# A change to a kernel

A Trainium2 kernel in raw Bass. Each change is traced through the code before it is run; then its result is given, and at the end why.

## The inputs

From the reference program:

~~~python
D_MODEL = 1024
BATCH = 1
SEQ = 256
DEPTH = 1
D_MIX = D_MODEL
ATTN_WIDTH = D_MIX // 2
CONV_WIDTH = D_MIX - ATTN_WIDTH
N_HEADS = 8
HEAD_DIM = ATTN_WIDTH // N_HEADS
CONV_KERNEL = 31
MOBA_BLOCK = 256
MOBA_TOPK = 3
Q_CHUNK = 64
ROPE_THETA = 10000.0
D_FF = -(-8 * D_MODEL // (3 * 256)) * 256
EPS = 1e-6
D_IN = 3 * ATTN_WIDTH + 2 * CONV_WIDTH
DEPTH_2 = 2
CHUNK = 64
HEAD_DIM_2 = 64
D_FF_2 = 2816
Q_BLOCK = 128
DSA_Q_BLOCK = 32
A_HEADS = D_MODEL // (4 * HEAD_DIM_2)
A_VDIM = 2 * HEAD_DIM_2
B_HEADS = D_MODEL // (2 * HEAD_DIM_2)
IDX_HEADS = 8
IDX_DIM = 32
TOPK_MAX = 256
C_HEADS = D_MODEL // HEAD_DIM_2
C_LEFT_CHUNKS = 8
MAX_REL = 256
REL_TABLE = MAX_REL + CHUNK
MIX_WIDTH = A_HEADS * A_VDIM + B_HEADS * HEAD_DIM_2
EVEN_SIZES = (2 * A_HEADS * HEAD_DIM_2, 2 * A_HEADS * HEAD_DIM_2, A_HEADS * A_VDIM,
              B_HEADS * HEAD_DIM_2, B_HEADS * HEAD_DIM_2, B_HEADS * HEAD_DIM_2,
              IDX_HEADS * IDX_DIM, IDX_DIM, IDX_HEADS)
def setup_inputs(seed=0):
    out = dict(first_inputs(seed))
    for name, value in second_inputs(seed + 1).items():
        if name != "x":
            out[name + "_2"] = value
    return out
def setup_inputs(seed=0):
    import zlib
    import numpy as np
    out = dict(_drawn_inputs(seed))
    spreads = {}
    factors = {'q_norm_g': 7.378,
     'k_norm_g': 6.8,
     'even_subln_2': 64.0,
     'odd_rel_bias_2': 4.661,
     'glu_b': 2.872,
     'conv_ln_g': 3.061,
     'norm2_g': 3.788,
     'norm_g_2': 3.266}
    for name, (base, spread) in spreads.items():
        noise = np.random.default_rng([zlib.crc32(name.encode()), seed]).standard_normal(out[name].shape)
        drawn = base * np.exp(spread * noise) if base else spread * noise
        out[name] = __import__('jax').numpy.asarray(drawn.astype(out[name].dtype))
    for name, factor in factors.items():
        out[name] = (out[name] * factor).astype(out[name].dtype)
    return out
~~~

## The kernel

This version passes the check below. Parts that the changes do not touch are left out, as marked.

~~~python
import math
from contextlib import ExitStack
import numpy as np
import concourse.bass as bass
from concourse import mybir
F32 = mybir.dt.float32
F32R = mybir.dt.float32r
ALU = mybir.AluOpType
ACT = mybir.ActivationFunctionType
AX = mybir.AxisListType
P = 128
S = 256
T = S // P
D = 1024
KT = D // P
# ... lines 16 to 21 stand in the diff
SLOTS = 6
LEAD = SLOTS - 1
TAPS = 31
# ... lines 25 to 30 left out
def host_tables():
    def rope(dim):
# ... lines 33 to 46 left out
def build(nc, a, out, phases):
    stack = ExitStack()
    with stack:
        def sb(name, shape, dt=F32):
            return stack.enter_context(nc.sbuf_tensor(name, shape, dt))
        def sem(name):
            return stack.enter_context(nc.semaphore(name))
        raw = sb("raw", [P, RAWS, UNIT])
        w_hi = sb("w_hi", [P, SLOTS, UNIT], F32R)
        w_lo = sb("w_lo", [P, SLOTS, UNIT], F32R)
        x_sb = sb("x_sb", [P, T, D])
        t_both = sb("t_both", [P, KT, 2, S], F32R)
        t_hi, t_lo = t_both[:, :, 0, :], t_both[:, :, 1, :]
# ... lines 60 to 67 left out
        rope = sb("rope", [P, T, 192])
# ... lines 69 to 74 left out
        psum = stack.enter_context(nc.psum_tensor("psum", [P, 8, 512], F32))
        bank = [psum[:, i, :] for i in range(8)]
        def wv(at, *shape):
            n = int(np.prod(shape))
            v = ws[:, at:at + n]
            if len(shape) == 1:
                return v
            names = "abcd"[:len(shape)]
            return v.rearrange(f"p ({' '.join(names)}) -> p {' '.join(names)}",
                               **{c: s for c, s in zip(names, shape)})
# ... lines 85 to 107 left out
        for ph in phases:
            if ph["kind"] != "mix":
                continue
            if ph["which"] == "first":
# ... lines 112 to 125 left out
                val = lambda i: (w, 2 * HW + UC * i, UC, ("v", v[:, :, UC * i:UC * (i + 1)]))
# ... lines 127 to 129 left out
            elif ph["which"] == "even":
                bq, bk, aq, ak = (wv(2560 + 1024 * i, 4, S) for i in range(4))
                av, bv = wv(6656, T, HW), wv(7680, T, HW)
                iq, ik = wv(8704, 2, S), wv(9216, S)
# ... lines 134 to 138 left out
                V["L"] = attention_plan(
                    16, lambda h: heads64((aq, bq)[h // 8], h % 8), lambda h: heads64((ak, bk)[h // 8], h % 8),
                    lambda h, kt: (av[:, kt, 128 * (h // 2):128 * (h // 2) + 128] if h < 8
                                   else bv[:, kt, 64 * h - 512:64 * h - 512 + wide4(h)]),
# ... lines 143 to 145 left out
                                  else table_mask(sel[:, 0:128], sel[:, 128:384]))(h, t), h0)
                V["L"].update(qz=(wv(2304, S), wv(9872, S)), q2=lambda h: (aq, bq)[h // 8][:, h % 8 // 2, :],
                              k2=lambda h: (ak, bk)[h // 8][:, h % 8 // 2, :], z0=0)
# ... lines 149 to 161 stand in the diff
                bias = wv(8448, 4, 256)
                V = dict(bias=bias, q=q, k=k, o=[wv(2304 + 512 * g, T, 256) for g in range(4)])
                def reversed_bias(h, t):
                    n = P * (t + 1)
                    b = bias[:, h % 4, 0:n]
                    return bass.AP(b.tensor, b.offset + n - 1, [list(b.ap[0]), [-1, n]])
                V["L"] = attention_plan(16, lambda h: heads64(q, h), lambda h: heads64(k, h),
                                        lambda h, kt: v[:, kt, 64 * h:64 * h + wide4(h)],
                                        lambda h, t: bank[6 + h // 4 % 2][:, 256 * t + 64 * (h % 4):256 * t + 64 * (h % 4) + wide4(h)],
                                        reversed_bias, h0, bias=True)
# ... lines 172 to 178 stand in the diff
        raw_in = [sem(f"raw_in{i}") for i in range(RAWS)]
        half_in = sem("half_in")
        half_hi = sem("half_hi")
# ... lines 182 to 193 left out
        spread_ok = sem("spread_ok")
        halves_out = sem("halves_out")
        diff_ok = sem("diff_ok")
# ... lines 197 to 202 stand in the diff
        x_ready = sem("x_ready")
        sq_done = sem("sq_done")
        ms_ready = sem("ms_ready")
# ... lines 206 to 226 left out
        bank_free = [sem(f"bank_free{i}") for i in range(4)]
        roped = sem("roped")
        rope_T = sem("rope_T")
        rope_kept = sem("rope_kept")
# ... lines 231 to 256 left out
        idx_added = sem("idx_added")
        bias_in = [sem(f"bias_in{i}") for i in range(4)]
        bias_set = sem("bias_set")
# ... lines 260 to 265 stand in the diff
        for ph in phases:
            ph["n0"] = n_units
            if ph["kind"] == "ffn":
                ph["f"] = n_ffn
                n_ffn += 1
# ... lines 271 to 283 stand in the diff
            ph["after"] = n_units
            ph["lo0"] = n_lo
            if ph.get("take") in ("add", "post"):
                ph["x0"] = n_x
                n_x += 2 * T
            n_lo += {"edge": 2 * T * (ph.get("g") is not None), "ffn": 0, "mix": 4}[ph["kind"]]
            n_rstd += {"edge": T * (ph.get("take") == "post") + T * (ph.get("g") is not None), "ffn": 0,
# ... lines 291 to 293 left out
        for ph, following in zip(phases, phases[1:]):
# ... lines 295 to 300 left out
        GLU_B, DW_B, LN_G, LN_B = 0, 8, 12, 16
        PARTS = CHUNKS + 1
        WIDE = CHUNKS - 3
        def col_src(w, c0, nc_=UC):
            return w.rearrange("(k p) n -> p k n", p=P)[:, :, bass.ds(c0, nc_)]
        def row_src(w, r0):
            return w[bass.ds(r0, UC), :].rearrange("(r p) n -> p r n", p=P)
        def raw_view(n, w, by_rows=False):
            v = raw[:, n % RAWS, 0:KT * w]
            return v.rearrange("p (r n) -> p r n", r=2) if by_rows else v.rearrange("p (k n) -> p k n", k=KT)
# ... lines 311 to 316 stand in the diff
            g, kind, c = i // 4, i % 2, i % 4 // 2
            return ph["n0"] + 4 + 2 * g + kind, 2 * (g % 2) + kind, g, kind, c
        ACT_CT, ACT_PE, DVE_PE = 1, 3, 2
        SINGLES = 11
# ... lines 321 to 327 left out
        def _(sp):
            def load(n, src, width=UC, by_rows=False, turn=0):
                if n >= RAWS:
                    sp.wait_ge(lo_done, n - RAWS + 1 + SLOTS * turn)
                sp.dma_start(raw_view(n, width, by_rows), src).then_inc(raw_in[n % RAWS], 16)
            for t in range(T):
                sp.dma_start(x_sb[:, t, :], a["x"][0, t * P:(t + 1) * P, :]).then_inc(x_in[t], 16)
            for ph in phases:
                n = ph["n0"]
                if ph["kind"] == "mix":
                    for w, c0, width, _ in ph["units"]:
                        if n == 0:
                            src = col_src(w, c0)
                            sp.dma_start(raw_view(0, UC)[:, 0:KT // 2, :], src[:, 0:KT // 2, :]).then_inc(half_in, 16)
                            sp.dma_start(raw_view(0, UC)[:, KT // 2:KT, :], src[:, KT // 2:KT, :]).then_inc(raw_in[0], 16)
# ... lines 343 to 348 left out
                elif ph["kind"] == "ffn":
                    load(n, col_src(ph["wg"], 0))
                    load(n + 1, col_src(ph["wu"], 0))
                    with sp.Fori(0, CHUNKS // 2) as i:
                        for j in range(2):
                            m = n + 2 + 3 * j
                            c0 = i * (2 * UC) + (1 + j) * UC
# ... lines 356 to 361 left out
        def _(act):
# ... lines 363 to 366 left out
            cur = [0]
# ... lines 368 to 373 left out
            def split_to(n):
                while cur[0] < min(n, N_UNITS):
                    split_hi(cur[0], widths.get(cur[0], UC))
                    cur[0] += 1
# ... lines 378 to 456 left out
            def ffn(ph):
                n0, c0 = ph["n0"], PARTS * ph["f"]
# ... lines 459 to 479 left out
                def last_silu(t):
# ... lines 481 to 484 left out
                    ts = slice(t * UC, (t + 1) * UC)
                    nc.scalar.activation(f_s[:, 0, ts], bank[4 + t][:, 0:UC], ACT.Silu).then_inc(silu_done, 1)
# ... lines 487 to 510 left out
                last_hi(1)
            def keep_rope(role, b):
                r = nx(rope_T) - 1
# ... lines 514 to 524 stand in the diff
            def keep_pt(L, h):
                act.wait_ge(pt_done, L["h0"] + h + 1)
                if h >= 2:
# ... lines 528 to 537 left out
            def mix_first(ph):
                V, n0, units = ph["views"], ph["n0"], ph["units"]
                L = V["L"]
                made = [0]
                def gate(j):
                    act.wait_ge(unit_used, n0 + j + 1)
                    b, i = ph["bank"][j], units[j][3][1]
                    for c in range(2):
                        ct = 2 * i + c
                        ins = nc.scalar.activation(V["sig"][:, ct, :], bank[b][:, c * S:(c + 1) * S], ACT.Sigmoid,
                                                   bias=p_col[:, GLU_B + 4 + ct:GLU_B + 5 + ct])
                    ins.then_inc(bank_free[b], 1)
                def taps(n):
                    for tap in range(made[0], made[0] + n):
                        for i, ct in enumerate((ACT_CT, ACT_PE)):
                            at = tap - i * SINGLES
                            if at < 0:
                                continue
                            src, w = V["hpad"][:, ct, at:at + S], tap_col[:, 4 * at + ct:4 * at + ct + 1]
                            if at == 0:
                                act.wait_ge(bank_free[1], ph["left"][1 + 2 * i])
                                ins = nc.scalar.activation(V["acc"][:, ct, :], src, ACT.Identity, scale=w, bias=p_col[:, DW_B + ct:DW_B + ct + 1])
                            else:
                                if tap > 2 and i == 0:
                                    act.wait_ge(tap_added, tap - 2)
                                ins = nc.scalar.activation(V["product"][:, tap % 2, i, :], src, ACT.Copy, scale=w)
# ... lines 564 to 738 left out
            def group_hi(g, b):
# ... lines 740 to 742 left out
                else:
                    nc.scalar.activation(t_hi[:, 2 * g:2 * g + 2, :], bank[b].rearrange("p (a s) -> p a s", a=2), ACT.Copy).then_inc(t_hi_ok, 1)
            def mix_odd(ph):
# ... lines 746 to 754 stand in the diff
                        act.wait_ge(unit_used, n + 1)
                    else:
                        act.wait_ge(first_half_done, 2 * g + kind + 1)
                    nc.scalar.activation(V["qk"[kind]][:, 2 * g + c, :], bank[b][:, c * S:(c + 1) * S], ACT.Copy,
# ... lines 759 to 776 left out
            act.dma_start(g_line, phases[0]["g"].unsqueeze(0)).then_inc(line_in, 16)
# ... lines 778 to 788 left out
        def _(pool):
# ... lines 790 to 823 left out
            for ph in phases:
# ... lines 825 to 836 left out
                elif ph["kind"] == "mix" and ph["which"] == "first":
# ... lines 838 to 852 left out
                    def build(n):
                        cols = tap_col.rearrange("p (k c) -> p k c", c=4)
                        for p in range(built[0], built[0] + n):
# ... lines 856 to 858 left out
                            shape = [P, hi - lo, P]
# ... lines 860 to 886 left out
                elif ph["kind"] == "mix" and ph["which"] == "even":
                    V, L, r0 = ph["views"], ph["views"]["L"], ph["r0"]
                    pool.wait_ge(rope_kept, r0 + 2)
                    for j in range(2, 4):
# ... lines 891 to 897 stand in the diff
                        if h == 12:
                            inv_root(st[:, 36:40])
                        if h == 13:
                            pool.wait_ge(rope_T, r0 + 10)
                            next_rows(True)
                elif ph["kind"] == "mix":
# ... lines 904 to 906 left out
                    for h in range(18):
# ... lines 908 to 915 left out
                        for half in range(2):
                            n = 256 - 64 * (1 - half)
                            pool.dma_start(bias[64 * half:64 * half + 64, h % 4, 256 - n:256],
                                           bass.AP(row.tensor, row.offset, [[1, 64], [1, n]])).then_inc(bias_in[h % 4], 16)
        @block.tensor
        def _(pe):
# ... lines 922 to 925 left out
            def three(o, lh, ll, rh, rl, start, stop):
                nc.tensor.matmul(o, lh, rh, start=start, stop=False)
                nc.tensor.matmul(o, lh, rl, start=False, stop=False)
                return nc.tensor.matmul(o, ll, rh, start=False, stop=stop)
# ... lines 930 to 954 left out
            def low_weights_last(out, ts, wh, wl):
                for k in range(KT):
                    tile_ready(0, k)
                    nc.tensor.matmul(out, t_hi[:, k, ts], wh(k), start=k == 0, stop=False)
                    nc.tensor.matmul(out, t_lo[:, k, ts], wh(k), start=False, stop=False)
                return lambda: [nc.tensor.matmul(out, t_hi[:, k, ts], wl(k), start=False, stop=k == KT - 1) for k in range(KT)]
            def first_tile_pair(n, b):
                pe.wait_ge(hi_done, n + 2)
                finish = low_weights_last(bank[b][:, :], slice(0, P), lambda k: pair_cols(w_hi, n, k), lambda k: pair_cols(w_lo, n, k))
                pe.wait_ge(lo_done, n + 2)
                finish()
            def first_tile(n, b, at):
                pe.wait_ge(hi_done, n + 1)
                wh, wl = w_cols(n)
                finish = low_weights_last(bank[b][:, at:at + UC], slice(0, P), lambda k: wh[:, k, :], lambda k: wl[:, k, :])
                pe.wait_ge(lo_done, n + 1)
                finish()
            def by_tokens_tile(n, b, t, width=UC, at=None):
                pe.wait_ge(lo_done, n + 1)
                wh, wl = w_cols(n, width)
                ts = slice(t * P, (t + 1) * P)
                at = t * UC if at is None else at
                for k in range(KT):
                    tile_ready(t, k)
                    mm = three(bank[b][:, at:at + width], t_hi[:, k, ts], t_lo[:, k, ts], wh[:, k, :], wl[:, k, :], k == 0, k == KT - 1)
                return mm
            def by_channels_wide(n, b, turn=0):
                pe.wait_ge(lo_done, n + 1 + turn * SLOTS)
                wh, wl = w_cols(n)
                for c in range(2):
                    o, cs = bank[b + c], slice(c * P, (c + 1) * P)
                    for k in range(KT):
                        mm = nc.tensor.matmul(o[:, :], wh[:, k, cs], t_both[:, k, :, :].rearrange("p a s -> p (a s)"),
                                              start=k == 0, stop=k == KT - 1)
                        if k == 0:
# ... lines 990 to 1009 stand in the diff
                for h in range(2):
                    for r in range(2):
                        mm = three(bank[2 * t + h][:, :], lh(r, t), ll(r, t), wh[:, r, h * 512:(h + 1) * 512],
                                   wl[:, r, h * 512:(h + 1) * 512], False, r == 1)
                    mm.then_inc(unit_used if h else last_half, 1)
            def by_rows(n, lh, ll, first=False, last=False, turn=0, tiles=range(T), rs=range(2)):
                pe.wait_ge(lo_done, n + 1 + turn * SLOTS)
# ... lines 1017 to 1024 left out
                elif T - 1 in tiles:
                    mm.then_inc(unit_used, 1)
                elif last:
                    mm.then_inc(summed0, 1)
            def edge(ph):
# ... lines 1030 to 1051 left out
            def turn_x(ph, t):
                if ph["g"] is None:
                    return
                for k in range(KT):
                    if k % 4 == 0:
                        pe.wait_ge(xn_ready, nx(xn_ready))
                    mm = nc.tensor.transpose(bank[ph["xb"][t] + k // 4][:, (k % 4) * P:(k % 4 + 1) * P],
                                             xn[:, t, k * P:(k + 1) * P], ident[:, :])
                    if k % 4 == 3:
                        mm.then_inc(x_T, 1)
            def ffn(ph):
                n0, c0 = ph["n0"], PARTS * ph["f"]
# ... lines 1064 to 1096 left out
                by_tokens_pair(n0, 5, 1).then_inc(unit_used, 2)
                by_tokens_pair(n0 + 2, 7, 1, lambda: turn_f(0, 0)).then_inc(unit_used, 2)
# ... lines 1099 to 1110 left out
                for t in range(T):
                    by_tokens_pair(n0 + 3 * last - 1, 4 + t, t).then_inc(unit_used if t else half_used, 2 if t else 1)
# ... lines 1113 to 1115 left out
                    if t:
                        turn_x(ph["next"], 0)
                    down(n0 + 3 * last + 2, last, last + t, last=True, tiles=(t,), halves=t and ph["next"]["g"] is None)
            def turn_rope(V, role, b):
                r = nx(roped) - 1
                pe.wait_ge(roped, r + 1)
                for p in range(1 if role[0] == "tail" else 2):
                    for t in range(T):
# ... lines 1124 to 1144 stand in the diff
                q, k = L["q"](h), L["k"](h)
                if "qz" in L:
                    pe.wait_ge(qz_ok, L["z0"] + h + 1)
# ... lines 1148 to 1170 left out
            def group_rows(ph, lo0, u, t, rs=range(2)):
# ... lines 1172 to 1175 left out
                else:
                    part = lambda f: lambda r, t: f[:, 2 * u + r, t * P:(t + 1) * P]
                    hi, lo = part(t_hi), part(t_lo)
                by_rows(ph["n0"] + len(ph["units"]) + u, hi, lo, first=u == 0, last=u == 3, tiles=(t,), rs=rs)
            def mix_even(ph):
                V, n0, r0 = ph["views"], ph["n0"], ph["r0"]
                L, units, left = V["L"], ph["units"], ph["left"]
                lo0 = seen[id(t_lo_ok)]
                def tile(u, t):
# ... lines 1185 to 1193 stand in the diff
                        pe.wait_ge(rope_kept, r0 + r - 1)
                    if r == 9:
                        pe.wait_ge(t_lo_ok, lo0 + 1)
                    turn_rope(V, units[u][3], rope_bank(r))
                def index(h):
                    if h == 0:
                        pe.wait_ge(rope_kept, r0 + 2)
                    if h < 4:
                        pe.wait_ge(ikz_first if h < 2 else ikz_ok, h % 2 + 1)
                    if h >= 2:
                        pe.wait_ge(idx_relu, h - 1)
                    q, k = V["iq"][:, h // 4, :], V["ikz"][:, h % 4, :]
                    o = bank[4 + h % 2]
                    nc.tensor.matmul(o[:, 0:128], q[:, 0:128], k[:, 0:128], start=True, stop=True)
                    nc.tensor.matmul(o[:, 128:384], q[:, 128:256], k, start=True, stop=True).then_inc(idx_done, 1)
                def scores(h):
                    if h == 0:
                        pe.wait_ge(idx_relu, 8)
                    if h % 4 == 0:
                        pe.wait_ge(rope_kept, r0 + 4 + h // 2)
# ... lines 1214 to 1216 left out
                def values(h):
                    if h % 4 == 0:
                        u = (4, 7, 10, 13)[h // 4]
                        pe.wait_ge(bank_free[ph["bank"][u]], left[u])
# ... lines 1221 to 1223 left out
                        pe.wait_ge(halves_out, 2)
                    if h == 12:
                        pe.wait_ge(t_lo_ok, lo0 + 2)
# ... lines 1227 to 1233 stand in the diff
                    tile(4 + i // 2, i % 2)
                    if i in turned_after:
                        turned(turned_after[i])
                    if i < 4:
                        index(2 * i)
                        index(2 * i + 1)
# ... lines 1240 to 1249 left out
                for u in (12, 13):
                    pe.wait_ge(bank_free[ph["bank"][u]], left[u])
# ... lines 1252 to 1265 left out
                pe.wait_ge(rope_kept, r0 + 10)
# ... lines 1267 to 1278 left out
                turn_x(ph["next"], 0)
                rows(3, 1, (1,))
                nx(t_lo_ok, 4)
# ... lines 1282 to 1288 stand in the diff
                    pe.wait_ge(lo_done, n + 1)
# ... lines 1290 to 1296 stand in the diff
                    for k in range(KT):
                        mm = three(bank[b][:, c * S:(c + 1) * S], wh[:, k, c * P:(c + 1) * P], wl[:, k, c * P:(c + 1) * P],
                                   t_hi[:, k, :], t_lo[:, k, :], k == 0, k == KT - 1)
                    mm.then_inc(unit_used if c else first_half_done, 1)
# ... lines 1301 to 1349 left out
            def mix_first(ph):
                V, n0, left = ph["views"], ph["n0"], ph["left"]
                L, units = V["L"], ph["units"]
# ... lines 1353 to 1368 left out
                def turned(u):
                    r = seen.get(id(roped), 0)
                    if r >= 1:
                        pe.wait_ge(rope_kept, r)
                    turn_rope(V, units[u][3], 7)
# ... lines 1374 to 1451 left out
        def _(dve):
# ... lines 1453 to 1457 left out
            def step(ins):
                steps[0] += 1
                ins.then_inc(dve_step, 1)
                return steps[0]
            def link(ins):
                dve.wait_ge(dve_step, step(ins))
            cur = [0]
            def split_lo(n, width=UC, turn=0):
                dve.wait_ge(hi_done, n + 1 + turn * SLOTS)
                w = KT * width
                nc.vector.tensor_tensor(w_lo[:, n % SLOTS, 0:w], raw[:, n % RAWS, 0:w], w_hi[:, n % SLOTS, 0:w].bitcast(F32),
                                        ALU.subtract).then_inc(lo_done, 1)
            def split_to(n):
# ... lines 1471 to 1477 stand in the diff
                if take == "post" and t == 0:
                    dve.wait_ge(grow_in, nx(grow_in, 16))
                ending = t and ph["g"] is None
                if t == 0:
                    dve.wait_ge(summed0, seen[id(summed0)])
                elif not ending:
                    dve.wait_ge(unit_used, ph["after"])
# ... lines 1485 to 1488 left out
                if take == "add":
                    for h in range(2):
                        hv = slice(h * 512, (h + 1) * 512)
                        nc.vector.tensor_tensor(x_sb[:, t, hv], bank[2 * t + h], x_sb[:, t, hv], ALU.add).then_inc(x_ready, 1)
                    nx(x_ready, 2)
                elif take == "post":
# ... lines 1495 to 1498 left out
                    dve.wait_ge(sq_done, nx(sq_done))
                    nc.vector.tensor_scalar(st[:, 8 + t:9 + t], st[:, 4 + 2 * t:5 + 2 * t], st[:, 5 + 2 * t:6 + 2 * t], EPS,
# ... lines 1501 to 1506 stand in the diff
                        hv = slice(h * 512, (h + 1) * 512)
                        nc.vector.scalar_tensor_tensor(out=x_sb[:, t, hv], in0=yg[:, t, hv], scalar=st[:, 8 + t:9 + t],
                                                       in1=x_sb[:, t, hv], op0=ALU.mult, op1=ALU.add).then_inc(x_ready, 1)
                    nx(x_ready, 2)
                if between:
                    between()
# ... lines 1513 to 1528 left out
            def edge_turned(ph, t):
                if ph["g"] is None:
                    return
                for half in range(2):
                    dve.wait_ge(t_hi_ok, nx(t_hi_ok))
                    ks, ts = slice(4 * half, 4 * half + 4), slice(t * P, (t + 1) * P)
                    nc.vector.tensor_tensor(t_lo[:, ks, ts], bank[ph["xb"][t] + half].rearrange("p (k s) -> p k s", k=4),
                                            t_hi[:, ks, ts].bitcast(F32), ALU.subtract).then_inc(t_lo_ok, 1)
            def input_edge(ph):
# ... lines 1538 to 1545 left out
                def turned(t, half):
                    dve.wait_ge(t_hi_ok, 2 * t + half + 1)
                    ks, ts = slice(4 * half, 4 * half + 4), slice(t * P, (t + 1) * P)
                    nc.vector.tensor_tensor(t_lo[:, ks, ts], bank[ph["xb"][t] + half].rearrange("p (k s) -> p k s", k=4),
                                            t_hi[:, ks, ts].bitcast(F32), ALU.subtract).then_inc(t_lo_ok, 1)
# ... lines 1551 to 1563 left out
                nc.vector.tensor_tensor(w_lo[:, 0, h], raw[:, 0, h], w_hi[:, 0, h].bitcast(F32), ALU.subtract).then_inc(half_lo, 1)
# ... lines 1565 to 1568 left out
            def edge(ph):
                if ph["take"] == "input":
                    input_edge(ph)
                    dve.wait_ge(half_lo, 1)
                    dve.wait_ge(hi_done, 1)
                    h = slice(UNIT // 2, UNIT)
                    nc.vector.tensor_tensor(w_lo[:, 0, h], raw[:, 0, h], w_hi[:, 0, h].bitcast(F32), ALU.subtract).then_inc(lo_done, 1)
# ... lines 1576 to 1578 left out
                if not ph["early"]:
                    edge_x(ph, 0)
                edge_turned(ph, 0)
                if ph["take"] == "add" and not ph["early"]:
                    split_to(ph["after"] + 2)
                    edge_x(ph, 1, lambda: split_to(ph["after"] + 3))
                    split_to(ph["after"] + 4)
# ... lines 1586 to 1591 stand in the diff
                edge_turned(ph, 1)
            def ffn(ph):
                n0, c0 = ph["n0"], PARTS * ph["f"]
                def chunk(c, turn=0):
# ... lines 1596 to 1604 left out
                    dve.wait_ge(silu_done, c0 + c + 1 + turn * 2)
# ... lines 1606 to 1608 left out
                    dve.wait_ge(prodhi_done, c0 + c + 1 + turn * 2)
                    nc.vector.tensor_tensor(f_lo[:, b, :], f_p[:, b, :], f_hi[:, b, :].bitcast(F32), ALU.subtract)\
                        .then_inc(prodlo_done, 1)
                def last_prod(t):
                    dve.wait_ge(silu_done, c0 + CHUNKS + t)
                    ts = slice(t * UC, (t + 1) * UC)
                    nc.vector.tensor_tensor(f_p[:, 0, ts], bank[4 + t][:, UC:2 * UC], f_s[:, 0, ts], ALU.mult).then_inc(prod_done, 1)
                def last_lo(t):
                    dve.wait_ge(prodhi_done, c0 + CHUNKS + t)
                    nc.vector.tensor_tensor(tile_of(f_lo[:, 0, :], t), bank[4 + t][:, 0:S].rearrange("p (c s) -> p c s", c=2),
                                            tile_of(f_hi[:, 0, :], t).bitcast(F32), ALU.subtract).then_inc(prodlo_done, 1)
# ... lines 1620 to 1624 left out
                def first_lo(c):
                    dve.wait_ge(prodhi_done, c0 + 1 + c)
                    nc.vector.tensor_tensor(f_lo[:, c, :], bank[4 + 2 * c][:, :], f_hi[:, c, :].bitcast(F32), ALU.subtract).then_inc(prodlo_done, 1)
# ... lines 1628 to 1644 left out
                edge_x(ph["next"], 0, late=lambda: last_prod(1))
                last_lo(1)
                split_to(n0 + 3 * CHUNKS + 3)
            def rope_parts(ph, j, tab):
                _, _, width, role = ph["units"][j]
                dim = role[1]
# ... lines 1651 to 1666 stand in the diff
                nc.vector.tensor_tensor(s_[:, :, :, hd:dim], x[:, :, :, 0:hd], sin[:, :, :, hd:dim], ALU.mult)\
                    .then_inc(bank_free[b], 1)
                dve.wait_ge(bank_free[b], ph["left"][j])
                return r, c_, s_, qr[:, r % 2, :, :].rearrange("p t (h d) -> p t h d", d=dim)
            def rope_unit(ph, j, tab):
                role = ph["units"][j][3]
                r, c_, s_, dst = rope_parts(ph, j, tab)
                if r >= 2:
                    dve.wait_ge(rope_T, r - 1)
                if role[0] == "tail":
                    four = [P, T, 4, role[1]]
                    nc.vector.tensor_tensor(dst[:, :, 0:4, :], c_.broadcast_to(four), s_.broadcast_to(four), ALU.add).then_inc(roped, 1)
                else:
                    nc.vector.tensor_tensor(dst, c_, s_, ALU.add).then_inc(roped, 1)
            def maxima(L, h):
# ... lines 1682 to 1686 left out
                for t, (lo, hi) in enumerate(((0, 128), (128, 384))):
                    c = 2 * h + t
                    ins = nc.vector.tensor_tensor_reduce(
                        out=s_buf[:, h % 2, lo:hi], in0=bank[4][:, lo:hi], in1=L["mask"](h, t), scale=-L["scale"],
                        scalar=3e38, op0=ALU.add, op1=ALU.min, accum_out=L["nmax"][:, c:c + 1])
                ins.then_inc(nmax_ok, 1)
# ... lines 1693 to 1697 left out
            def mix_first(ph):
# ... lines 1699 to 1701 left out
                at, last, parts = [0], {}, {}
                def taps(n):
                    for tap, ct in DVE_TAPS[at[0]:at[0] + n]:
                        src, w = V["hpad"][:, ct, tap:tap + S], tap_col[:, 4 * tap + ct:4 * tap + ct + 1]
                        acc = bank[2][:, ct // 2 * S:(ct // 2 + 1) * S]
                        final = (tap + 1, ct) not in DVE_TAPS
                        if tap == 0:
                            ins = nc.vector.tensor_scalar(acc, src, w, p_col[:, DW_B + ct:DW_B + ct + 1], ALU.mult, ALU.add)
                        else:
                            dve.wait_ge(dve_step, last[ct])
                            ins = nc.vector.scalar_tensor_tensor(out=V["acc"][:, ct, :] if final else acc, in0=src, scalar=w, in1=acc,
# ... lines 1713 to 1718 left out
                def glu(j):
# ... lines 1720 to 1722 left out
                    for c in range(2):
                        ct = 2 * i + c
                        ins = nc.vector.scalar_tensor_tensor(
# ... lines 1726 to 1826 left out
            def take_eight(V):
                for t, (lo, hi) in enumerate(tiles):
                    ins = nc.vector.max(out=st[:, 144 + 8 * t:152 + 8 * t], in_=V["sel"][:, lo:hi])
                link(ins)
                for t, (lo, hi) in enumerate(tiles):
                    ins = nc.vector.match_replace(out=V["sel"][:, lo:hi], in_to_replace=st[:, 144 + 8 * t:152 + 8 * t],
                                                  in_values=V["sel"][:, lo:hi], imm_value=TAKEN)
                link(ins)
            def group_out(L, g, o, b):
                rs = inverse_sums(L, 4 * g, 4 * g + 4).rearrange("p (h t) -> p t h", t=T)
                nc.vector.tensor_tensor(o.rearrange("p t (h d) -> p t h d", d=64), bank[b].rearrange("p (t h d) -> p t h d", t=T, d=64),
                                        rs.unsqueeze(3).broadcast_to([P, T, 4, 64]), ALU.mult).then_inc(o_ready, 1)
            def group_lo(g, b):
                dve.wait_ge(t_hi_ok, nx(t_hi_ok))
                if g < 2:
                    nc.vector.tensor_tensor(f_lo[:, g, :], bank[b][:, :], f_hi[:, g, :].bitcast(F32), ALU.subtract).then_inc(t_lo_ok, 1)
                else:
                    ks = slice(2 * g, 2 * g + 2)
                    nc.vector.tensor_tensor(t_lo[:, ks, :], bank[b].rearrange("p (a s) -> p a s", a=2), t_hi[:, ks, :].bitcast(F32),
                                            ALU.subtract).then_inc(t_lo_ok, 1)
            def mix_even(ph):
                V, n0 = ph["views"], ph["n0"]
                L = V["L"]
# ... lines 1850 to 1857 stand in the diff
                def halves(g):
                    rs = inverse_sums(L, 4 * g, 4 * g + 4).rearrange("p (q c t) -> p q c t", c=2, t=T)
                    link(nc.vector.tensor_scalar(rs[:, :, 1, :], rs[:, :, 1, :], st[:, 24:25], None, ALU.mult))
                    for c in range(2):
                        ins = nc.vector.tensor_tensor(
# ... lines 1863 to 1865 left out
                    ins.then_inc(halves_out, 1)
                def difference(g):
                    dve.wait_ge(halves_out, g + 1)
                    nc.vector.tensor_tensor(V["oa"][g], V["oa"][g], V["oa1"][g], ALU.subtract).then_inc(diff_ok, 1)
# ... lines 1870 to 1873 left out
                def head_scale(g):
# ... lines 1875 to 1878 left out
                    nc.vector.tensor_tensor(oa[g], oa[g], subln[:, :].unsqueeze(1).broadcast_to([P, 4, P]), ALU.mult).then_inc(o_ready, 1)
# ... lines 1880 to 1904 left out
                take(1)
                maxima(L, 3)
# ... lines 1907 to 1912 stand in the diff
                rope_of(8)
                take(1)
                maxima(L, 7)
# ... lines 1916 to 1928 stand in the diff
                maxima(L, 9)
                rope_of(11)
# ... lines 1931 to 1975 left out
            def setup():
# ... lines 1977 to 1980 left out
                for i in range(2):
                    ins = nc.vector.tensor_tensor_reduce(out=f_s[:, i, 0:64], in0=lam_in[:, 128 * i:128 * i + 64],
# ... lines 1983 to 1985 left out
                for i in range(2):
# ... lines 1987 to 1989 left out
                    ins = nc.vector.tensor_tensor(qk_rope[:, i, :, 96:128], rope[:, :, 96:128], g[:, :, 0:32], ALU.mult)
# ... lines 1991 to 2009 left out
    def edge(take, g, row=None, scale=None):
# ... lines 2011 to 2035 left out
~~~

## The check

Each version is built for the chip and then run in the instruction-level simulator with its race detector on. The run must end, and the outputs must be finite and agree with the reference within bounds. A version can fail by a data race, a semaphore race, a deadlock, NaN or inf, wrong values, a read of memory that it has not written, or a refusal by the build. The simulator fills memory that was never written with NaN and refuses most reads of bytes that still belong to an earlier tile.

## Change 1, to the kernel above

~~~diff
--- before.py
+++ after.py
@@ -16,6 +16,7 @@
 FF = 2816
 UC = 256
 UNIT = KT * UC
+IC = (UC + 40) // 2
 CHUNKS = FF // UC
 HW = 512
 RAWS = 3
@@ -149,13 +150,16 @@
                 h0 += 16
                 w = a["even_w_in_2"][0]
                 at = 3 * HW
-                turned = lambda c0, dst, i: (w, c0 + UC * i, UC, ("rope", 64, dst[:, 2 * i:2 * i + 2, :], None))
-                val = lambda c0, dst, i: (w, c0 + UC * i, UC, ("v", dst[:, :, UC * i:UC * (i + 1)]))
-                ph["units"] = [(w, 6 * HW, UC, ("rope", 32, iq, None)), (w, 6 * HW + UC, 40, ("tail", 32, ik, None)),
-                               turned(0, aq, 0), turned(HW, ak, 0), val(2 * HW, av, 0), turned(0, aq, 1), turned(HW, ak, 1), val(2 * HW, av, 1),
-                               turned(at, bq, 0), turned(at + HW, bk, 0), val(at + 2 * HW, bv, 0),
-                               turned(at, bq, 1), turned(at + HW, bk, 1), val(at + 2 * HW, bv, 1)]
-                ph["bank"] = [0, 1, 2, 3] + [j % 2 for j in range(10)]
+                b_qk, a_qk = (wv(2560 + 2048 * i, 2, 4, S) for i in range(2))
+                def turned(c0, qk, i):
+                    tile_rows = lambda t: qk[:, :, 2 * i:2 * i + 2, t * P:(t + 1) * P].rearrange("p u c s -> p c u s")
+                    return [(w, c0 + HW * t + UC * i, UC, ("rope", 64, tile_rows(t), t)) for t in range(T)]
+                val = lambda c0, dst, i: [(w, c0 + UC * i, UC, ("v", dst[:, :, UC * i:UC * (i + 1)]))]
+                ph["units"] = ([(w, 6 * HW, IC, ("rope", 32, iq, None)), (w, 6 * HW + IC, IC, ("tail", 32, ik, None))]
+                               + turned(0, a_qk, 0) + val(2 * HW, av, 0) + turned(0, a_qk, 1) + val(2 * HW, av, 1)
+                               + turned(at, b_qk, 0) + val(at + 2 * HW, bv, 0) + turned(at, b_qk, 1) + val(at + 2 * HW, bv, 1))
+                ph["bank"] = [1, 1, 0, 3] + [j % 2 for j in range(10)]
+                ph["pairs"] = [2, 5, 8, 11]
                 ph["w_out"] = a["even_w_out_2"][0]
             else:
                 q, k, v = wv(2304, 8, S), wv(4352, 8, S), wv(6400, T, D)
@@ -172,7 +176,10 @@
                 V["L"].update(qz=(wv(9472, S), wv(9728, S)), q2=lambda h, q=q: q[:, h // 2, :], k2=lambda h, k=k: k[:, h // 2, :], z0=16)
                 h0 += 16
                 w = a["odd_w_in_2"][0]
-                ph["units"] = ([(w, 2 * D + UC * i, UC, ("v", v[:, :, UC * i:UC * (i + 1)])) for i in range(4)]
+                ph["bank"] = [0, 2, 1, 3]
+                ph["pairs"] = [0, 2]
+                ph["units"] = ([(w, 2 * D + UC * i, UC, ("v", v[:, i % 2, HW * (i // 2):HW * (i // 2 + 1)].rearrange("p (a s) -> p a s", a=2)))
+                                for i in range(4)]
                                + [(w, D * kind + UC * i, UC, ("c",)) for i in range(4) for kind in range(2)])
                 ph["w_out"] = a["odd_w_out_2"][0]
             ph["views"] = V
@@ -197,6 +204,7 @@
         hi_done = sem("hi_done")
         lo_done = sem("lo_done")
         unit_used = sem("unit_used")
+        pair_half = sem("pair_half")
         consts_set = sem("consts_set")
         params_T = sem("params_T")
         params_ok = sem("params_ok")
@@ -260,6 +268,7 @@
         lam_sum = sem("lam_sum")
         lam_exp = sem("lam_exp")
         out_done = sem("out_done")
+        n_pairs = 0
         n_units = n_ffn = n_rope = n_rstd = n_lo = n_x = 0
         widths = {}
         uses = [0] * 4
@@ -271,13 +280,15 @@
                 n_units += 3 * CHUNKS
             elif ph["kind"] == "mix":
                 ph["r0"] = n_rope
+                ph["half_at"] = {j: n_pairs + i + 1 for i, j in enumerate(ph.get("pairs", []))}
+                n_pairs += len(ph["half_at"])
                 n_rope += sum(u[3][0] in ("rope", "tail") for u in ph["units"])
                 ph["left"] = []
                 for j, u in enumerate(ph["units"]):
                     widths[n_units + j] = u[2]
                     if ph["which"] == "odd" and j >= 4:
                         continue
-                    b = ph.setdefault("bank", [j % 4 for j in range(12)])[j]
+                    b = ph["bank"][j]
                     uses[b] += 1
                     ph["left"].append(uses[b])
                 n_units += len(ph["units"]) + 4
@@ -311,6 +322,8 @@
         def halves_of(b):
             v = psum[:, b:b + 2, :]
             return v[:, :, 0:S], v[:, :, S:2 * S]
+        def item_done(ph, j):
+            return (pair_half, ph["half_at"][j]) if j in ph["half_at"] else (unit_used, ph["n0"] + j + 1)
         def rope_bank(r):
             return 6 + r % 2 if r < 4 else 2 + r % 2
         def half_of(ph, i):
@@ -514,11 +527,13 @@
                 act.wait_ge(rope_T, r + 1)
                 n = S if role[0] == "tail" else 2 * S
                 src = bank[b][:, 0:n]
-                if role[0] != "tail":
+                if role[3] is not None and role[1] == 64 and len(role[2].shape) == 4:
+                    src = src.rearrange("p (c u s) -> p c u s", c=2, u=2)
+                elif role[0] != "tail":
                     src = src.rearrange("p (a s) -> p a s", a=2)
                 nc.scalar.activation(role[2], src, ACT.Copy).then_inc(rope_kept, 1)
             def keep_unit(ph, j):
-                act.wait_ge(unit_used, ph["n0"] + j + 1)
+                act.wait_ge(*item_done(ph, j))
                 b = ph["bank"][j]
                 nc.scalar.activation(ph["units"][j][3][1], bank[b][:, :].rearrange("p (a s) -> p a s", a=2), ACT.Copy)\
                     .then_inc(bank_free[b], 1)
@@ -746,9 +761,13 @@
                 V, n0 = ph["views"], ph["n0"]
                 L = V["L"]
                 split_to(n0 + 6)
-                for j in range(4):
-                    keep_unit(ph, j)
-                    split_to(n0 + 7 + j)
+                keep_unit(ph, 0)
+                keep_unit(ph, 2)
+                split_to(n0 + 7)
+                keep_unit(ph, 1)
+                split_to(n0 + 8)
+                keep_unit(ph, 3)
+                split_to(n0 + 10)
                 for i in range(16):
                     n, b, g, kind, c = half_of(ph, i)
                     if c:
@@ -891,7 +910,7 @@
                         nc.gpsimd.tensor_scalar(V["ikz"][:, j, :], V["ik"], st[:, 56 + j:57 + j], None, ALU.mult).then_inc(ikz_ok, 1)
                     for h in range(16):
                         if h % 4 == 0:
-                            pool.wait_ge(rope_kept, r0 + 3 + h // 2)
+                            pool.wait_ge(rope_kept, r0 + 4 + h // 2)
                         pad(L, h)
                         if h == 9:
                             inv_root(st[:, 32:36])
@@ -990,20 +1009,26 @@
                             for j in range(KT):
                                 nc.tensor.matmul(o[:, 0:S], wl[:, j, cs], t_hi[:, j, :], start=False, stop=False)
                 mm.then_inc(unit_used, 1)
-            def pair_cols(w, n, k):
+            def pair_cols(w, n, k, width=UC):
                 a, b = n % SLOTS, (n + 1) % SLOTS
-                v = w[:, a, k * UC:(k + 1) * UC]
-                return bass.AP(v.tensor, v.offset, [list(v.ap[0]), [(b - a) * UNIT, 2], [1, UC]])
-            def by_tokens_pair(n, b, t, between=None):
+                v = w[:, a, k * width:(k + 1) * width]
+                return bass.AP(v.tensor, v.offset, [list(v.ap[0]), [(b - a) * UNIT, 2], [1, width]])
+            def by_tokens_pair(n, b, t, between=None, width=UC, ks=range(KT)):
                 pe.wait_ge(lo_done, n + 2)
                 ts = slice(t * P, (t + 1) * P)
-                for k in range(KT):
+                for k in ks:
                     tile_ready(t, k)
                     if between and k == KT // 2:
                         between()
-                    mm = three(bank[b][:, :], t_hi[:, k, ts], t_lo[:, k, ts], pair_cols(w_hi, n, k), pair_cols(w_lo, n, k),
-                               k == 0, k == KT - 1)
+                    mm = three(bank[b][:, 0:2 * width], t_hi[:, k, ts], t_lo[:, k, ts], pair_cols(w_hi, n, k, width),
+                               pair_cols(w_lo, n, k, width), k == 0, k == KT - 1)
                 return mm
+            def first_pair_turning(n, b, turns):
+                pe.wait_ge(hi_done, n + 2)
+                finish = low_weights_last(bank[b][:, :], slice(0, P), lambda k: pair_cols(w_hi, n, k), lambda k: pair_cols(w_lo, n, k))
+                turns()
+                pe.wait_ge(lo_done, n + 2)
+                return finish()[-1]
             def by_halves(n, lh, ll, t):
                 pe.wait_ge(lo_done, n + 1)
                 wh, wl = [w[:, n % SLOTS, :].rearrange("p (r n) -> p r n", r=2) for w in (w_hi, w_lo)]
@@ -1124,21 +1149,17 @@
                         mm = nc.tensor.transpose(bank[b][:, p * S + t * P:p * S + (t + 1) * P],
                                                  V["qr"][:, r % 2, t, p * P:(p + 1) * P], ident[:, :])
                 mm.then_inc(rope_T, 1)
-            def first_four(ph, then={}):
+            def first_four(ph, b0, b1, width=UC, then=None):
                 n0 = ph["n0"]
                 for j in range(4):
-                    if ph["left"][j] > 1:
-                        pe.wait_ge(bank_free[j], ph["left"][j] - 1)
-                for j in range(4):
-                    if j == 2:
-                        pe.wait_ge(x_ready, ph["edge"]["x0"] + 3)
-                    if j == 3:
-                        turn_x(ph["edge"], 1)
-                    by_tokens_tile(n0 + j, j, 0, ph["units"][j][2])
-                for j in range(4):
-                    by_tokens_tile(n0 + j, j, 1, ph["units"][j][2]).then_inc(unit_used, 1)
-                    if j in then:
-                        then[j]()
+                    if ph["left"][j] > ph["bank"][0:j + 1].count(ph["bank"][j]):
+                        pe.wait_ge(bank_free[ph["bank"][j]], ph["left"][j] - ph["bank"][0:j + 1].count(ph["bank"][j]))
+                mm = by_tokens_pair(n0, b0[0], 0, width=width)
+                if width == UC:
+                    mm.then_inc(pair_half, 1)
+                first_pair_turning(n0 + 2, b1[0], lambda: turn_x(ph["edge"], 1)).then_inc(pair_half, 1)
+                by_tokens_pair(n0, b0[1], 1, width=width).then_inc(unit_used, 2)
+                by_tokens_pair(n0 + 2, b1[1], 1, then).then_inc(unit_used, 2)
             def head_scores(L, h):
                 if h:
                     pe.wait_ge(nmax_ok, L["h0"] + h)
@@ -1185,9 +1206,13 @@
                     b = ph["bank"][u]
                     if t == 0:
                         pe.wait_ge(bank_free[b], left[u] - 1)
-                    mm = by_tokens_tile(n0 + u, b, t)
+                    first = [v for v in (u, u - 1) if v in ph["pairs"]]
+                    if first:
+                        mm = by_tokens_pair(n0 + first[0], b, u - first[0], ks=range(4 * t, 4 * t + 4))
+                    else:
+                        mm = by_tokens_tile(n0 + u, b, t)
                     if t:
-                        mm.then_inc(unit_used, 1)
+                        mm.then_inc(*((pair_half, 1) if u in ph["pairs"] else (unit_used, 2 if first else 1)))
                 def turned(u):
                     r = seen.get(id(roped), 0) - r0
                     if r >= 2:
@@ -1227,7 +1252,8 @@
                     head_values(L, h)
                 def rows(u, t, rs=range(2)):
                     group_rows(ph, lo0, u, t, rs)
-                first_four(ph, {2: lambda: turned(0), 3: lambda: turned(1)})
+                first_four(ph, (1, 2), (0, 3), IC, lambda: turned(0))
+                turned(1)
                 turned_after = {0: 2, 1: 3, 5: 5, 7: 6, 11: 8, 13: 9, 17: 11, 18: 12}
                 begun = {**{4 + h: h for h in range(8)}, **{7 + h: h for h in range(8, 13)}}
                 for i in range(20):
@@ -1282,7 +1308,7 @@
             def mix_odd(ph):
                 V, n0 = ph["views"], ph["n0"]
                 L = V["L"]
-                first_four(ph)
+                first_four(ph, (0, 2), (1, 3))
                 lo0 = seen[id(t_lo_ok)]
                 def half(i):
                     n, b, g, kind, c = half_of(ph, i)
@@ -1290,7 +1316,7 @@
                     if c:
                         pe.wait_ge(qk_kept, 4 * g + kind + 1)
                     elif g < 2:
-                        pe.wait_ge(bank_free[b], ph["left"][b])
+                        pe.wait_ge(bank_free[b], ph["left"][ph["bank"].index(b)])
                     else:
                         pe.wait_ge(qk_kept, 4 * (g - 2) + 3 + kind)
                     wh, wl = w_cols(n)
@@ -1471,7 +1497,15 @@
                 while cur[0] < min(n, N_UNITS):
                     split_lo(cur[0], widths.get(cur[0], UC))
                     cur[0] += 1
-            def edge_x(ph, t, between=None, late=None):
+            def split_pieces(n, pieces):
+                for i in pieces:
+                    dve.wait_ge(hi_done, n + 1)
+                    at = slice(i * UNIT // 4, (i + 1) * UNIT // 4)
+                    ins = nc.vector.tensor_tensor(w_lo[:, n % SLOTS, at], raw[:, n % RAWS, at], w_hi[:, n % SLOTS, at].bitcast(F32), ALU.subtract)
+                if i == 3:
+                    ins.then_inc(lo_done, 1)
+                    cur[0] = n + 1
+            def edge_x(ph, t, between=None, late=None, early=None):
                 take = ph["take"]
                 if t == 0:
                     nx(summed0)
@@ -1501,6 +1535,8 @@
                                             ALU.add, ALU.add).then_inc(ms_ready, 1)
                     if ending:
                         post_gain(1)
+                    if early:
+                        early()
                     dve.wait_ge(rstd_ready, nx(rstd_ready))
                     dve.wait_ge(yg_done, nx(yg_done, 2))
                     for h in range(2):
@@ -1586,6 +1622,11 @@
                 elif ph["take"] == "post" and not ph["early"]:
                     edge_x(ph, 1, lambda: split_to(cur[0] + 1))
                     split_to(ph["after"] + 4)
+                elif ph["take"] == "post":
+                    n = ph["after"] + 3
+                    split_to(n)
+                    some = lambda *pieces: lambda: split_pieces(n, pieces)
+                    edge_x(ph, 1, early=some(0), between=some(1, 2), late=some(3))
                 else:
                     split_to(ph["after"] + 3)
                     edge_x(ph, 1, lambda: split_to(ph["after"] + 4))
@@ -1651,16 +1692,18 @@
                 r = nx(roped) - 1
                 if r:
                     dve.wait_ge(roped, r)
-                w = dim if role[0] == "tail" else width
+                w = dim if role[0] == "tail" else UC
                 H, hd = w // dim, dim // 2
                 b, (t1, t2, qr) = ph["bank"][j], (ph["views"][n] for n in ("t1", "t2", "qr"))
-                x = bank[b][:, :].rearrange("p (t w) -> p t w", t=T)[:, :, 0:w].rearrange("p t (h d) -> p t h d", d=dim)
+                both = psum[:, b:b + T, 0:2 * IC] if width == IC else bank[b][:, :].rearrange("p (t w) -> p t w", t=T)
+                at = UC if role[0] == "tail" else 0
+                x = both[:, :, at:at + w].rearrange("p t (h d) -> p t h d", d=dim)
                 cos = tab[:, :, 0:dim].unsqueeze(2).broadcast_to([P, T, H, dim])
                 sin = tab[:, :, dim:2 * dim].unsqueeze(2).broadcast_to([P, T, H, dim])
                 c_ = t1[:, 0:T * w].rearrange("p (t h d) -> p t h d", t=T, h=H)
                 s_ = t2[:, 0:T * w].rearrange("p (t h d) -> p t h d", t=T, h=H)
                 if role[0] == "tail":
-                    iw = bank[b][:, :].rearrange("p (t w) -> p t w", t=T)[:, :, dim:dim + 8]
+                    iw = both[:, :, at + dim:at + dim + 8]
                     nc.vector.tensor_scalar(ph["views"]["iw"], iw, 1.0 / 16, None, ALU.mult)
                 nc.vector.tensor_tensor(c_, x, cos, ALU.mult)
                 nc.vector.tensor_tensor(s_[:, :, :, 0:hd], x[:, :, :, hd:dim], sin[:, :, :, 0:hd], ALU.mult)
@@ -1850,8 +1893,9 @@
                 oa = [v.rearrange("p t (q d) -> p (t q) d", d=P) for v in V["oa"]]
                 def rope_of(u):
                     role = ph["units"][u][3]
-                    dve.wait_ge(unit_used, n0 + u + 1)
-                    rope_unit(ph, u, rope[:, :, 0:128] if role[1] == 64 else rope[:, :, 128:192])
+                    dve.wait_ge(*item_done(ph, u))
+                    one = lambda t: rope[:, t, 0:128].unsqueeze(1).broadcast_to([P, 2, 128])
+                    rope_unit(ph, u, rope[:, :, 128:192] if role[1] == 32 else one(role[3]))
                 def take(n):
                     for _ in range(n):
                         take_eight(V)
@@ -1907,6 +1951,7 @@
                 take(2)
                 maxima(L, 4)
                 split_to(n0 + 11)
+                take(1)
                 maxima(L, 5)
                 halves(0)
                 maxima(L, 6)
@@ -1916,13 +1961,13 @@
                 difference(0)
                 rope_of(9)
                 split_to(n0 + 12)
-                take(2)
+                split_to(n0 + 13)
                 halves(1)
                 head_norm(0)
+                take(1)
                 sel = V["sel"]
                 link(nc.vector.tensor_scalar(sel, sel, TAKEN / 2, -NEG, ALU.is_le, ALU.mult))
                 link(nc.vector.tensor_scalar(sel, sel, NEG, None, ALU.add))
-                split_to(n0 + 13)
                 head_scale(0)
                 maxima(L, 8)
                 difference(1)
~~~

### Trace

1. Hunks in order.
 - `IC = (UC + 40) // 2` = 148.
 - Even views: `b_qk`, `a_qk`, new `units`, `bank` = [1,1,0,3,0,1,...], `pairs` = [2,5,8,11].
 - Odd: `bank` [0,2,1,3], `pairs` [0,2], per-token-tile `v` targets.
 - Semaphore `pair_half`; counter `n_pairs`, map `half_at`; the `setdefault` for banks goes; `item_done`.
 - Act: `keep_rope` 4-D source, `keep_unit` wait, order of odd keeps.
 - Pool: `rope_kept` threshold 3 becomes 4.
 - PE: `pair_cols`/`by_tokens_pair` gain width and `ks`; `first_pair_turning`; `first_four` rewritten; `tile`; `half` index.
 - DVE: `split_pieces`, `early` in `edge_x`, early post edge, `rope_parts` over two banks, `rope_of`, moved takes and splits.

2. Columns. `EVEN_SIZES` sums to 512·6 + 256 + 32 + 8 = 3368. Unit 0 loads 3072..3219 and unit 1 loads 3220..3367, so the last column is inside. The pair writes `bank[b][:, 0:296]`, with rhs pattern [2,148]: 296 columns, under 512. Column 256 is the start of ik, 288..295 is iw. `rope_parts` reads `psum[:, 1:3, 0:296]`, `at` = 0 with w = 256 for unit 0, and `at` = 256 with 32 then 8 columns for the tail. These agree with `by_tokens_pair(n0, b0[0], 0)` in bank 1 and `b0[1]` in bank 2. Unit 0's read crosses into unit 1's columns, but `unit_used` rises by 2 only after both. Closed.

3. Do q and k land in the right tables? `wv(2560 + 2048 * i, 2, 4, S)` gives b at 2560 (bq) and 3584 (bk), a at 4608 (aq) and 5632 (ak): the old places. Unit 2 loads aq columns at 0, unit 3 ak columns at 512. The pair fills bank 0 with [q|k] of token tile 0, bank 3 with [q|k] of tile 1. In `qr` the "t" axis is then q/k, and `turn_rope` writes column `p*S + t*P`, that is (c u s). `tile_rows` is permuted "p u c s -> p c u s" with 128 tokens. Shapes [P,2,2,128] on both sides. The angle table is `rope[:, t, 0:128]` broadcast over q/k, and q and k used the same 0:128 before. Closed by `src.rearrange("p (c u s) -> p c u s", c=2, u=2)`.

4. Semaphore counts in even. `half_at` is {2:1, 5:2, 8:3, 11:4}. PE: first pair tile 0 has no increment as width is IC; unit 2's tile 0 gives pair_half 1; tile 1 of 0/1 gives unit_used n0+2; tile 1 of 2/3 gives n0+4. `tile(4,1)` gives n0+5; `tile(5,1)` pair_half 2; `tile(6,1)` +2, n0+7; `tile(7,1)` n0+8; at the end 11 gives pair_half 4, 12 gives n0+13, 13 gives n0+14. `item_done` matches each. In odd the halves are 5 and 6, and only PE increments this semaphore. Closed.

5. Split accumulation: `ks=range(4 * t, 4 * t + 4)` runs k 0..3 in t=0 and 4..7 in t=1; start at 0, stop at 7. Unit 5 stays in bank 1 and unit 6 in bank 0; between unit 5's halves `index` uses banks 4 and 5, and the rope turns, which use 6, 7, 2, 3, fall outside the halves of both units. The Trainium skill says a first matmul clears the `has_written` bits of a whole bank, so separate banks matter, and they are separate. Closed for the printed work.

6. Bank 2 is used by even units 0/1 without an entry in `bank`. Prior contents: the preceding tile-1 sums, banks 2 and 3. The removed `x_ready` wait guarded them. Now bank 2 is written after `turn_x(ph["edge"], 1)`, which waits `xn_ready` of tile 1, built from the updated `x_sb`, so `edge_x` has read both. Odd writes banks 0 and 1 first, then turns, then 2 and 3. Next writer of bank 2 is rope 4 via `rope_bank`; PE waits `roped` for unit 5, after DVE waited `bank_free` for units 0 and 1. Bank 3 follows likewise with rope 5. Closed.

7. `bank_free` thresholds: in even j=0 and j=1 share bank 1, and `left - count` gives the prior count for both. `tile(4,0)` waits unit 2's release of bank 0, `tile(5,0)` both releases of bank 1. In odd, `ph["left"][ph["bank"].index(b)]` finds the real user. For "first" the bank list is in omitted lines; `taps` waits `bank_free[1]` against `left[1]` and `left[3]`, so units 1 and 3 share bank 1, which the old default j%4 would not give. A list is set there. Closed.

8. Pads and scores: heads 0..3 need both token tiles, ropes 3 and 4, hence `r0 + 4 + h // 2`: 4, 6, 8, 10. PE has the same. Closed.

9. Odd keeps: bank 0 is tile 0, columns 0..511, into `v[:, 0, 0:512]`; bank 2 tile 1; banks 1 and 3 the upper 512. Act's `split_to(n0+7)` needs unit 0 used, supplied by the tile-1 pair, which does not need keep 1. `split_to(n0+10)` needs units 2 and 3, after keep 3. No cycle.

10. `first_pair_turning`: hi products in bank 0 (odd: 1), transposes into the edge's banks, then low products after `lo_done` n0+4. It needs `hi_done` n0+4 before the turn. DVE's pieces 0, 1 and 2, 3 together cover 2048 columns (unit 3 is UC wide), and only piece 3 increments `lo_done`. Could `early` wait for a hi that Act makes only after `x_ready`? Act's edge order and the place of `late` are left out, so this stays open. `turned(0)` at k == 4 needs unit_used n0+1, already given; tile 1's transposes have been evacuated by then.

11. Weight ring. A pair needs two units of lo at its first tile. Unit 12's slot comes from unit 6, used at i=5. Pair 11/12 starts at i=14 and needs lo n0+13; DVE reaches that right after `rope_of(9)` (i=11), before `halves(1)`. `maxima(8)`, from scores at i=15, comes later. Pair 8/9 at i=8 needs lo n0+10 before `maxima(4)`. `split_to(n0+11)` is printed after `maxima(4)`, so an earlier split must reach n0+10; lines 1880 to 1904 are left out. Likewise pair 5/6 at i=2 needs n0+7. Slots allow both early, since units 0..3 are done, but the place is not printed.

12. Takes: +1, −2, +1, total unchanged; all precede the `sel` threshold, and each `take_eight` links. The 4-D broadcast operands fit. Closed.

13. No fault is established. The riskiest access is the uncounted use of bank 2, closed by the `xn_ready` wait in `turn_x` before and the `roped` wait after. The remaining risk is a deadlock through split positions in omitted lines (steps 10 and 11). The forecast is a pass.

Verdict before the run: it passes the check (chance of passing: 75 in 100).

### Result

The version deadlocked.

~~~text
DeadlockException: Deadlock detected!
simulate(): machine quiescent with 6 timeline(s) still parked — deadlock:
  The program has branches, so an instruction said to be still to come may never run.
  Core 0: DVE is stuck at I-10417 (TensorTensor, kernel.py:1504): hi_done (Sem123) is 213 and must be >= 217. Everything found on this core that adds to it has run; ACT I-2025 (Activation, kernel.py:386) is the last in program order.
  Core 0: PE is stuck at I-10436 (EventSemaphore, just after kernel.py:948): barrier_Pool_Activation_PE_DVE_SP_release (Sem97) is 0 and must be >= 1. PL I-10443 (EventSemaphore) would add 4, but comes 1 instruction after I-10442, where PL is stuck.
  Core 0: PL is stuck at I-10442 (EventSemaphore, just after kernel.py:818): barrier_Pool_Activation_PE_DVE_SP_gather (Sem96) is 1 and must be >= 4. SP I-10439 (Drain, just after kernel.py:345) would add 1, but comes 1 instruction after I-10428, where SP is stuck; 2 more instructions would add to it.
  Core 0: SP is stuck at I-10428 (UnconditionalBranch, just after kernel.py:345): out_done (Sem195) is 16 and must be >= 48. ACT I-2050 (DMACopy, kernel.py:425) would add 16, but ACT is stuck at it; 1 more instruction would add to it.
  Core 0: ACT is stuck at I-2050 (DMACopy, kernel.py:425): x_ready (Sem130) is 30 and must be >= 31. DVE I-10420 (TensorScalarPtr, kernel.py:1544) would add 1, but comes 2 instructions after I-10417, where DVE is stuck; 1 more instruction would add to it.
~~~

## Trying a fix

DVE stands at line 1504, the subtraction in `split_pieces`, behind `dve.wait_ge(hi_done, n + 1)`. It needs 217, so `n` is 216; with `n = ph["after"] + 3`, `ph["after"]` is 213. `hi_done` is 213 and everything that adds to it has run: all units are split, and this edge has none after it. Act's and DVE's `split_to` stop at `N_UNITS`; the new `split_pieces` does not, and the change sends the last edge to it through `early=some(0)`. That call precedes the `x_ready` increments, so Act's output DMA stays at 30 of 31, SP's `out_done` at 16 of 48, and Pool and PE wait at the barrier. Step 10 asked about order, but this unit never exists. A repair must make absent units a no-op. A guard inside `split_pieces` covers all three callbacks; no other printed split lacks the bound.

~~~diff
--- before.py
+++ after.py
@@ -1499,4 +1499,6 @@
                     cur[0] += 1
             def split_pieces(n, pieces):
+                if n >= N_UNITS:
+                    return
                 for i in pieces:
                     dve.wait_ge(hi_done, n + 1)
~~~

With `n` at 216 and 213 units, the guard issues no wait and no subtraction, so DVE goes on to `rstd_ready`, `yg_done` and the two `x_ready` increments that Act's output needs. Edges with a following phase keep their pieces, and these already ran without a deadlock. No count or space changes. The remaining risk is wrong values, or a fault in the last instructions or at the end that the stop hid; it is small, since all earlier phases completed. Chance of passing: 91 in 100.

The patched version passed the check.

The pass confirms the cause; the patched version was not run on a chip. The guard cures the fault: where no unit is left it drops the wait together with the split. It gives up nothing of the change, and existing units are still split in pieces. "No other printed split lacks the bound" is false: `edge` splits unit 0 directly behind `dve.wait_ge(hi_done, 1)`, which is harmless because unit 0 exists. The branch on `take == "post"` was another place to mend.

## Why change 1 failed

A semaphore wait may ask for no more than the increments that the program issues. The code caps this in the loop of `split_to`, `while cur[0] < min(n, N_UNITS):`.

Before the change, an early post edge took the final `else`, where both splits go through `split_to`, so the last edge asked for nothing.

A chip would hang too: the Trainium skill's page on debugging hangs lists unsatisfiable semaphore waits as a cause (not run).

The trace in hindsight. Step 10 went wrong. It asked of `split_pieces` only "Could `early` wait for a hi that Act makes only after `x_ready`?" and left the answer to Act's unprinted order. It assumed that unit `ph["after"] + 3` always exists.

The printed code shows otherwise. The capped loop of `split_to` stands directly above `split_pieces`, which has no cap. `ending = t and ph["g"] is None`, with `post_gain(1)` inside the post branch, shows that a post edge can be the final one. The feed-forward code calls `edge_x(ph["next"], 0, ...)` and tests `ph["next"]["g"] is None`, which points to that edge being started early.

Step 13 forecast a pass and placed the remaining deadlock risk in split positions in omitted lines, while the uncapped wait stood in the printed `split_pieces`; the patched version moves none of those of step 11 and passes. The count in step 10, four pieces covering 2048 columns with one increment, holds.

To carry over. When a capped helper such as `split_to` is replaced by one that waits on a semaphore directly, run the new path for the last phase and compare its threshold with the total number of increments.
